# Two-layer conditioned transformer with hybrid mixer, dense FFN and eight-expert layer

A Trainium2 kernel in raw Bass, and a series of changes to it. Each change is traced through the code, then its result is given.

The kernel runs two layers over three 128-token tiles: modulated norm, input projection, attention with a gated and a convolution branch, output projection, then a dense feed-forward in layer 0 and eight routed experts in layer 1. The sync queue streams weight chunks into three `raw` slots; the scalar engine copies each to `whi`, the vector engine forms the remainder in `wlo`, and the tensor engine, except in `ada`, multiplies in three products. The gpsimd queue loads bias rows, caches and small operands. The tensor, vector and scalar engines share the eight banks of `ps`, and all engines are ordered only by counting semaphores such as `s_lo`, `s_pe`, `s_modr` and `s_cvd`. Many operations of one engine that depend on each other go through `Chain`, which waits for each to complete; others wait on a semaphore of their own, such as `s_ss`.

## The inputs

The reference program's inputs, by name, type and shape:

~~~text
x_prompt: float32 [1, 128, 1024]
x_sample: float32 [1, 256, 1024]
cache_k: float32 [1, 2, 128, 8, 64]
cache_v: float32 [1, 2, 128, 8, 64]
c: float32 [1, 1024]
c_ctx: float32 [1024]
w_ada: float32 [2, 1024, 6144]
b_ada: float32 [2, 6144]
norm_g: float32 [2, 4, 1024]
w_in: float32 [2, 1024, 2816]
w_out: float32 [2, 1024, 1024]
rpb: float32 [2, 8, 15, 31]
g_v: float32 [2, 256]
w_s: float32 [2, 4, 128, 128]
b_s: float32 [2, 4, 128]
w_conv: float32 [2, 256, 3]
w_ffn_gu: float32 [1, 1024, 5632]
w_ffn_d: float32 [1, 2816, 1024]
w_router: float32 [1, 1024, 8]
w_moe_gu: float32 [1, 8, 1024, 5632]
w_moe_d: float32 [1, 8, 2816, 1024]
~~~

## The kernel

This version passes the check below. Parts that the changes do not touch are left out, as marked.

~~~python
from contextlib import ExitStack
import concourse.bass as bass
from concourse import mybir
F32 = mybir.dt.float32
F32R = mybir.dt.float32r
I32 = mybir.dt.int32
U32 = mybir.dt.uint32
ALU = mybir.AluOpType
ACT = mybir.ActivationFunctionType
AX_X = mybir.AxisListType.X
P = 128
NT = 3
D = 1024
KT = D // P
DEPTH = 2
HD = 64
NH = 8
D_ATT, D_CM, D_CV = 512, 256, 256
D_IN = 3 * D_ATT + 2 * D_CM + 3 * D_CV
OQ, OK, OV = 0, D_ATT, 2 * D_ATT
OU = 3 * D_ATT
OVM = OU + D_CM
OB = OVM + D_CM
OC = OB + D_CV
OH = OC + D_CV
D_FF = 2816
FK = D_FF // P
NE = 8
N_MOD = 6
EPS = 1e-6
NEG = -1e30
GW = 64
KH, KW = 8, 16
NDR = 6
ROWS = 4
SCALE = HD ** -0.5
CHUNK = 2048
RAW = 3
X_AFTER = 5
SPL = 3
ADA_B = N_MOD * D // 512
WIN_B = 6
N_ADA, N_WIN, N_WOUT = 2 * ADA_B, 11, 4
GU_B = D_FF // 256
N_GU, N_WD = 2 * GU_B, FK // 2
N_FFN = N_GU + N_WD
ADA_SEQ = [0, 1, 2, 3, 4, 5, 10, 11, 6, 7, 8, 9]
HEAD = 4
ADA_IN_WIN = {w: HEAD + w - 1 for w in range(1, 1 + ADA_B - HEAD)}
ADA_IN_WD = {2 * i + 1: i for i in range(HEAD)}
# ... lines 51 to 64 left out
STREAM = stream()
PLACE = {c: n for n, c in enumerate(STREAM)}
EXP0 = len(STREAM)
assert EXP0 % RAW == 0 and N_FFN % RAW == 0
def turned(i):
    return sum(b // 2 not in (2, 5) for b in ADA_SEQ[:i + 1])
def mix_col(kt):
    return [OQ, OQ + 128, OQ + 256, OQ + 384, OU, OU + 128, OB, OB + 128][kt]
def build(nc, x_prompt, x_sample, cache_k, cache_v, c, c_ctx, w_ada, b_ada, norm_g, w_in, w_out, rpb,
          g_v, w_s, b_s, w_conv, w_ffn_gu, w_ffn_d, w_router, w_moe_gu, w_moe_d,
          y_prompt, y_sample, new_k, new_v, x_park, rpb_pad):
    with ExitStack() as ctx:
        ctx.enter_context(nc.allow_non_contiguous_dma(reason="a few small vectors go to columns"))
        def sb(name, shape, dt=F32):
            return ctx.enter_context(nc.sbuf_tensor(name, shape, dt))
        def sem(name):
            return ctx.enter_context(nc.semaphore(name))
# ... lines 82 to 159 left out
        ps = ctx.enter_context(nc.psum_tensor("ps", [P, 8, 512], F32))
# ... lines 161 to 163 left out
        s_gcol = sem("s_gcol")
        s_raw = [sem(f"s_raw{i}") for i in range(RAW)]
        s_hi = sem("s_hi")
        s_lo = sem("s_lo")
        s_pe = sem("s_pe")
        s_dv = sem("s_dv")
        s_ac = sem("s_ac")
        s_po = sem("s_po")
        s_sil = sem("s_sil")
        s_cs = sem("s_cs")
        s_brow = [sem(f"s_brow{i}") for i in range(2)]
        s_gb = sem("s_gb")
        s_modr = sem("s_modr")
        s_colmm = sem("s_colmm")
        s_modc = sem("s_modc")
        s_ss = sem("s_ss")
        s_sq = sem("s_sq")
        s_xn = sem("s_xn")
        s_tr = sem("s_tr")
        s_hf = sem("s_hf")
        s_xhi = sem("s_xhi")
        s_xlo = sem("s_xlo")
# ... lines 186 to 208 left out
        s_pv = sem("s_pv")
        s_o = sem("s_o")
        s_mt = sem("s_mt")
        s_mhi = sem("s_mhi")
        s_mlo = sem("s_mlo")
        s_y = sem("s_y")
        s_gtc = sem("s_gtc")
        s_gt = sem("s_gt")
        s_xr = sem("s_xr")
        s_sg = sem("s_sg")
        s_pm = sem("s_pm")
        s_ht = sem("s_ht")
        s_hhi = sem("s_hhi")
        s_hlo = sem("s_hlo")
        s_park = sem("s_park")
        s_back = sem("s_back")
        s_wr = sem("s_wr")
        s_bt = sem("s_bt")
        s_btc = sem("s_btc")
        s_lg = sem("s_lg")
        s_rt = sem("s_rt")
        s_rte = sem("s_rte")
        s_hot = sem("s_hot")
        s_cur = sem("s_cur")
# ... lines 233 to 247 left out
        N_CONST = 11
        SPLITS_IN_GATHER = {1: 1, 3: 2}
        GATHER_BANK = [6, 7, 0, 1, 2, 3, 4, 5]
        UNITS = [(t, h) for t in (1, 2, 0) for h in range(0, NH, 2)]
        NU = len(UNITS)
        def chunk_src(n):
            def rows(w, k):
                w = w.rearrange("(k p) n -> p k n", p=P)
                return [w[:, 0:k // 2, :], w[:, k // 2:k, :]], k
# ... lines 257 to 268 left out
        def ada_stage(l, i):
            return f if l and i < HEAD else stage
# ... lines 271 to 285 left out
            def __init__(self, eng, s):
                self.eng, self.s, self.n = eng, s, 0
            def __call__(self, ins):
                self.n += 1
                ins.then_inc(self.s, 1)
                self.eng.wait_ge(self.s, self.n)
# ... lines 292 to 307 left out
        def _(sp):
            def load(n):
                if n >= RAW:
                    sp.wait_ge(s_lo, n - RAW + 1)
                src, k = chunk_src(n)
                for to, of in zip(raw_parts(n % RAW, k), src):
                    sp.dma_start(to, of).then_inc(s_raw[n % RAW], 16)
            sp.dma_start(sil[:, :, 0], c_ctx.rearrange("(k p) -> p k", p=P)).then_inc(s_c, 16)
            sp.dma_start(sil[:, :, 1], c[0].rearrange("(k p) -> p k", p=P)).then_inc(s_c, 16)
            for n in range(X_AFTER):
                load(n)
            sp.dma_start(x[:, 0, :], x_prompt[0]).then_inc(s_x, 16)
            sp.dma_start(x[:, 1:3, :], x_sample[0].rearrange("(t p) d -> p t d", p=P)).then_inc(s_x, 16)
            for n in range(X_AFTER, EXP0):
                load(n)
            with sp.Fori(0, NE) as e:
                gu = w_moe_gu[0, bass.ds(e, 1), :, :].rearrange("e k n -> (e k) n")
                dn = w_moe_d[0, bass.ds(e, 1), :, :].rearrange("e k n -> (e k) n")
                for j in range(N_FFN):
                    sp.wait_ge(s_lo, e * N_FFN + (EXP0 + j - RAW + 1))
                    src, k = ffn_src(gu, dn, j)
                    for to, of in zip(raw_parts(j % RAW, k), src):
                        sp.dma_start(to, of).then_inc(s_raw[j % RAW], 16)
        @block.gpsimd
        def _(pool):
# ... lines 333 to 337 left out
            def clear_brow(l, i):
                chain(pool.memset(ada_stage(l, i)[:, 2, :], 0.0))
            def brow(l, i):
                if i >= 2:
                    pool.wait_ge(s_modr, ADA_B * l + i - 1)
                o = b_ada[l, 512 * ADA_SEQ[i]:512 * ADA_SEQ[i] + 512].offset
                pool.dma_start(ada_stage(l, i)[0:33:32, 2, 512 * (i % 2):512 * (i % 2) + 512],
                               bass.AP(b_ada.tensor, o, [[0, 2], [1, 512]])).then_inc(s_brow[i % 2], 16)
            def norm_row(l, j):
                pool.dma_start(stage[:, 1, :], bass.AP(norm_g.tensor, norm_g[l, j, :].offset, [[0, P], [1, D]])
                               ).then_inc(s_gb, 16)
# ... lines 349 to 376 left out
            for l in range(DEPTH):
                if l:
                    pool.wait_ge(s_tr, 2 * KT)
                    clear_brow(l, 0)
                    brow(l, 0)
# ... lines 382 to 394 left out
                pool.dma_start(rpb_pad[l], pad[0:56, :].rearrange("p (a k) -> p a k", a=1).to_broadcast([56, GW, 127])
                               ).then_inc(s_pad, 16)
                brow(l, 6)
                brow(l, 7)
                norm_row(l, 3)
                pool.wait_ge(s_pad, (16 * NH + 16) * (l + 1))
                for h in range(NH):
                    for r2 in range(2):
                        o = rpb_pad[l].offset + (7 * h + 1 - r2) * GW * 127 + GW - 1
                        pool.dma_start(bias[GW * r2:GW * r2 + GW, h, :].rearrange("p (m k) -> p m k", m=NDR),
                                       bass.AP(rpb_pad.tensor, o, [[126, GW], [GW * 127, NDR], [1, GW]])
                                       ).then_inc(s_ld[l][0], 16)
                brow(l, 8)
                pool.dma_start(gvb[:, :], bass.AP(g_v.tensor, g_v[l].offset, [[0, P], [1, D_CM]])
                               ).then_inc(s_ld[l][2], 16)
                pool.dma_start(ck[:, :], cache_k[0, l].rearrange("p h d -> p (h d)")).then_inc(s_ld[l][4], 16)
                pool.dma_start(ws[:, :, :], w_s[l].rearrange("h p q -> p h q")).then_inc(s_ld[l][1], 16)
                pool.dma_start(cv[:, :], cache_v[0, l].rearrange("p h d -> p (h d)")).then_inc(s_ld[l][5], 16)
                pool.dma_start(bs[:, :], b_s[l].rearrange("h p -> p h")).then_inc(s_ld[l][2], 16)
                for i in range(9, ADA_B):
                    brow(l, i)
                pool.wait_ge(s_modc, 2 * l + 2)
                pool.dma_start(wcb[:, :, :].rearrange("p c j -> p (c j)"),
                               bass.AP(w_conv.tensor, w_conv[l].offset, [[0, P], [1, 3 * D_CV]])
                               ).then_inc(s_ld[l][3], 16)
            pool.wait_ge(s_mlo, 2 * KT)
            pool.dma_start(wr[:, :, :], w_router[0].rearrange("(k p) e -> p k e", p=P)).then_inc(s_wr, 16)
            pool.wait_ge(s_xr, 9)
            pool.dma_start(x_park.rearrange("(t p) d -> p t d", p=P), x[:, :, :]).then_inc(s_park, 16)
            chain(pool.memset(ones[:, :], 1.0))
            chain(pool.memset(before[:, :], 1.0))
            pool.affine_select(out=before[:, :], in_=before[:, :], compare_op=ALU.is_gt, fill=0.0, base=0,
                               pattern=[[1, P]], channel_multiplier=-1).then_inc(s_tri, 1)
            pool.wait_ge(s_ga, NE * KT)
            pool.wait_ge(s_park, 16)
            pool.dma_start(x[:, :, :], x_park.rearrange("(t p) d -> p t d", p=P)).then_inc(s_back, 16)
        @block.scalar
        def _(act):
            chain = Chain(act, s_ac)
            state = {"n": 0}
            def split(n, j=None):
                s = (n if j is None else j) % SPL
                if j is None:
                    act.wait_ge(s_raw[s], 32 * (n // RAW + 1))
                    if n >= SPL:
                        act.wait_ge(s_pe, n - SPL + 1)
                else:
                    e = n
                    act.wait_ge(s_raw[s], e * (32 * N_FFN // RAW) + 32 * ((EXP0 + j) // RAW + 1))
                    act.wait_ge(s_pe, e * N_FFN + (EXP0 + j - SPL + 1))
                act.activation(whi[s][:, :], raw[s][:, :], ACT.Copy).then_inc(s_hi, 1)
            def upto(n):
                while state["n"] <= min(n, EXP0 + 2):
                    split(state["n"])
                    state["n"] += 1
            def rms(r, t, src, junk, width):
                act.activation(junk, src, ACT.Square, accum_out=ss[:, r, t:t + 1]).then_inc(s_ss, 1)
                act.wait_ge(s_ss, NT * r + t + 1)
                act.activation(rs[:, r, t:t + 1], ss[:, r, t:t + 1], ACT.Sqrt, bias=eps[:, 0:1], scale=1.0 / width
                               ).then_inc(s_sq, 1)
            def norm(s, l, half, n_next):
# ... lines 456 to 466 left out
                for kt in range(KT):
                    act.wait_ge(s_tr, KT * s + kt + 1)
                    p6 = ps[:, 6 + kt % 2, :]
                    sh, sc = modc[:, 2 * half, kt, :], modc[:, 2 * half + 1, kt, :]
                    act.activation(hf[:, kt, 0:P], p6[:, 0:P], ACT.Identity, bias=sh[:, 0:1], scale=sc[:, 0:1])
                    ins = act.activation(hf[:, kt, P:3 * P], p6[:, P:3 * P], ACT.Identity,
                                         bias=sh[:, 1:2], scale=sc[:, 1:2])
                    ins.then_inc(s_hf, 1)
            def residual(s, l, half):
                r = 5 * l + 2 + 2 * half
                flat = hf[:, :, :].rearrange("p a n -> p (a n)")
                for t in range(NT):
                    if s == 3:
                        act.wait_ge(s_acc, NT * NE + t + 1)
                        src = f[:, t, :]
                    else:
                        if t < NT - 1:
                            act.wait_ge(s_y, 2 * s + t + 1)
                        else:
                            last = ("wout", l, N_WOUT - 1) if half == 0 else ("ffn", 0, N_FFN - 1)
                            act.wait_ge(s_pe, PLACE[last] + 1)
                        src = ps[:, 2 * t:2 * t + 2, :].rearrange("p a n -> p (a n)")
                    rms(r, t, src, flat[:, D * t:D * t + D] if s < 3 else junk[:, :], D)
            def gates(s):
                for i in range(4):
                    act.wait_ge(s_gt, 4 * s + i + 1)
                    act.activation(f[:, i // 2, 512 * (i % 2):512 * (i % 2) + 512], ps[:, 6 + i % 2, :], ACT.Copy
                                   ).then_inc(s_gtc, 1)
# ... lines 495 to 504 left out
            def gate_up(T, k, e=None):
# ... lines 506 to 511 left out
                for b in range(GU_B):
# ... lines 513 to 515 left out
                    else:
                        act.wait_ge(s_pe, e * N_FFN + (EXP0 + 2 * b + 2))
                    if b:
                        act.wait_ge(s_ht, k * 2 * GU_B + 2 * b)
# ... lines 520 to 533 left out
            def gather_next(T, e):
                gather(T, e, SPLITS_IN_GATHER)
            def expert(T, e):
# ... lines 537 to 544 left out
                with act.If(e < NE - 1):
                    split(e + 1, 0)
                act.wait_ge(s_pe, e * N_FFN + (EXP0 + N_FFN))
                for t in range(T):
                    ins = act.activation(yhi[:, t, :], ps[:, 2 * t:2 * t + 2, :].rearrange("p a n -> p (a n)"),
# ... lines 550 to 552 left out
            for l in range(DEPTH):
                norm(2 * l, l, 0, PLACE["win", l, 0] + 1)
                for b in range(WIN_B):
                    n = PLACE["win", l, min(2 * b + 1, N_WIN - 1)]
                    upto(n + 2)
                    w = 512 if b < 5 else 256
                    for t in range(NT):
# ... lines 560 to 562 left out
                            act.wait_ge(s_pe, n + 1)
                        act.activation(pr[:, t, 512 * b:512 * b + w], ps[:, 2 * t + b % 2, 0:w], ACT.Copy
                                       ).then_inc(s_pr, 1)
                    if b == 2:
                        act.wait_ge(s_pr, NT * WIN_B * l + 9)
                        act.dma_start(new_k[0, l].rearrange("p h d -> p (h d)"), pr[:, 0, OK:OK + D_ATT]
                                      ).then_inc(s_kv, 16)
                        act.dma_start(new_v[0, l].rearrange("p h d -> p (h d)"), pr[:, 0, OV:OV + D_ATT]
                                      ).then_inc(s_kv, 16)
                    if b == 4:
                        act.wait_ge(s_pr, NT * WIN_B * l + 12)
                        act.activation(pr[:, :, OU:OU + 512], pr[:, :, OU:OU + 512], ACT.Gelu_apprx_tanh
                                       ).then_inc(s_gel, 1)
                        act.wait_ge(s_gel, l + 1)
                        for t in range(NT):
                            rms(5 * l + 1, t, pr[:, t, OVM:OVM + D_CM], f[:, t, 0:D_CM], D_CM)
                for i in range(0, 9, 2):
                    act.wait_ge(s_qk, 9 * l + i + 1)
                    if i == 8:
                        dst, w = ckT[:, :, :].rearrange("p a n -> p (a n)"), 4 * P
                    else:
                        dst, w = (qT if i < 4 else kT)[:, i % 4, :], NT * P
                    act.activation(dst, ps[:, 6 + i % 2, 0:w], ACT.Copy).then_inc(s_qka, 1)
                def exp(u):
                    w = P if UNITS[u][0] == 0 else NT * P
# ... lines 588 to 609 left out
                n = PLACE["wout", l, N_WOUT - 1] + 2
                upto(n - 1)
                gates(2 * l)
                upto(n)
                act.wait_ge(s_kv, 32 * (l + 1))
                residual(2 * l, l, 0)
                norm(2 * l + 1, l, 1, n)
                if l == 0:
                    gate_up(NT, 0)
                    ahead(N_FFN - 1, None)
                    gates(1)
                    upto(PLACE["win", 1, 0] + 1)
                    residual(1, 0, 1)
            act.wait_ge(s_rt, 1)
            act.activation(ge[:, :, 1], ge[:, :, 0], ACT.Exp).then_inc(s_rte, 1)
            act.wait_ge(s_park, 16)
            for i in range(6):
                act.wait_ge(s_bt, i + 1)
                t, h = divmod(i, 2)
                act.activation(x[:, t, 512 * h:512 * h + 512], ps[:, 6 + i % 2, :], ACT.Copy).then_inc(s_btc, 1)
            upto(EXP0 + 2)
            act.wait_ge(s_nt, 1)
            T0 = act.value_load(ntile[0:1, 0:1], min_val=0, max_val=3)
            by_tiles(act, T0, gather, 0)
            with act.Fori(0, NE) as e:
                T = act.value_load(ntile[0:1, bass.ds(e, 1)], min_val=0, max_val=3)
                next_T = act.value_load(ntile[0:1, bass.ds(e + 1, 1)], min_val=0, max_val=3)
                by_tiles(act, T, expert, e)
                by_tiles(act, next_T, gather_next, e + 1, lambda: None)
            residual(3, 1, 1)
# ... lines 640 to 645 left out
        def _(dve):
            chain = Chain(dve, s_dv)
            state = {"n": 0}
            def split(n, j=None):
                s = (n if j is None else j) % SPL
                if j is None:
                    dve.wait_ge(s_hi, n + 1)
                else:
                    dve.wait_ge(s_hi, n * N_FFN + (EXP0 + j + 1))
                dve.tensor_tensor(wlo[s][:, :], raw[s][:, :], whi[s][:, :].bitcast(F32), ALU.subtract
                                  ).then_inc(s_lo, 1)
            def upto(n):
                while state["n"] <= min(n, EXP0 + 2):
                    split(state["n"])
                    state["n"] += 1
            def inverse_rms(r, t):
                dve.wait_ge(s_sq, NT * r + t + 1)
                chain(dve.reciprocal(rs[:, r, t:t + 1], rs[:, r, t:t + 1]))
# ... lines 664 to 669 left out
            def ada(l, i):
                n = PLACE["ada", l, 2 * i + 1]
                upto(n + 2)
                dve.wait_ge(s_pe, n + 1)
                dve.wait_ge(s_brow[i % 2], 16 * (ADA_B // 2 * l + i // 2 + 1))
                mod, h = divmod(ADA_SEQ[i], 2)
                st = ada_stage(l, i)
# ... lines 677 to 682 left out
                else:
                    if i >= 2:
                        dve.wait_ge(s_colmm, turned(ADA_B) * l + turned(i - 2))
                    dve.tensor_tensor(st[:, 0, 512 * (i % 2):512 * (i % 2) + 512], ps[:, 6, :], row, ALU.add
                                      ).then_inc(s_modr, 1)
            def mod_columns(l, half):
                dve.wait_ge(s_colmm, turned(ADA_B) * l + HEAD * (half + 1))
                dve.wait_ge(s_gcol, 16 * 2 * DEPTH)
                m = 2 * half
                src = [ps[:, 7, 16 * i:16 * i + 16].rearrange("p (k g) -> p k g", g=2) for i in (m, m + 1)]
                dve.tensor_copy(modc[:, m, :, :], src[0])
                for g in range(2):
                    ins = dve.scalar_tensor_tensor(out=modc[:, m + 1, :, g], in0=src[1][:, :, g], scalar=1.0,
                                                   in1=gcol[:, l, half, :], op0=ALU.add, op1=ALU.mult)
                ins.then_inc(s_modc, 1)
            def norm(s, l, half):
# ... lines 699 to 704 left out
                for kt in range(KT if s < 3 else 0):
                    dve.wait_ge(s_hf, KT * s + kt + 1)
                    dve.tensor_copy(xhi[:, kt, :], hf[:, kt, :]).then_inc(s_xhi, 1)
                    dve.wait_ge(s_xhi, KT * s + kt + 1)
                    dve.tensor_tensor(xlo[:, kt, :], hf[:, kt, :], xhi[:, kt, :].bitcast(F32), ALU.subtract
                                      ).then_inc(s_xlo, 1)
            def residual(s, l, half):
                r = 5 * l + 2 + 2 * half
                for t in range(NT):
                    g = min(t, 1)
                    inverse_rms(r, t)
                    if s == 3:
                        dve.wait_ge(s_gt, 12 + g + 1)
                        dve.wait_ge(s_back, 16)
                        y, z1 = f[:, t, :], f[:, t, :]
                        gate = ps[:, 2 * g:2 * g + 2, :].rearrange("p a n -> p (a n)")
                    else:
                        dve.wait_ge(s_gtc, 4 * s + 4)
                        y, z1 = ps[:, 2 * t:2 * t + 2, :].rearrange("p a n -> p (a n)"), f[:, 2, :]
                        gate = f[:, g, :]
                    chain(dve.scalar_tensor_tensor(out=z1, in0=y, scalar=rs[:, r, t:t + 1], in1=gate,
                                                   op0=ALU.mult, op1=ALU.mult))
                    dve.tensor_tensor(x[:, t, :], x[:, t, :], z1, ALU.add).then_inc(s_xr, 1)
# ... lines 728 to 771 left out
            def gather_next(T, e):
                gather(T, e, SPLITS_IN_GATHER)
# ... lines 774 to 786 left out
            for l in range(DEPTH):
# ... lines 788 to 821 left out
                ins.then_inc(s_cm, 1)
                def convolve():
                    dve.wait_ge(s_sh, l + 1)
                    dve.wait_ge(s_ld[l][3], 16)
                    dve.wait_ge(s_z, l + 1)
                    def tap(j):
                        return wcb[:, :, j].rearrange("p (a c) -> p a c", a=1).to_broadcast([P, NT, D_CV])
                    yc, yt = pr[:, :, OC:OC + D_CV], pr[:, :, OH:OH + D_CV]
                    yb = pr[:, :, OB:OB + D_CV]
                    chain(dve.tensor_tensor(yc, z[:, :, :], tap(1), ALU.mult))
                    chain(dve.tensor_tensor(yt, ps[:, 4:7, 0:256], tap(0), ALU.mult))
                    chain(dve.tensor_tensor(yc, yc, yt, ALU.add))
                    chain(dve.tensor_tensor(yt, ps[:, 4:7, 256:512], tap(2), ALU.mult))
                    chain(dve.tensor_tensor(yc, yc, yt, ALU.add))
                    dve.tensor_tensor(yb, yb, yc, ALU.mult).then_inc(s_cvd, 1)
                dve.wait_ge(s_bias, l + 1)
                def soft(u):
                    t, h = UNITS[u]
                    s, b = u % 4, 2 * (u % 2)
                    dve.wait_ge(s_sc, NU * l + u + 1)
                    if u >= 4:
                        dve.wait_ge(s_pt, NU * l + u - 3)
                    if t == 0:
                        w = P
                        chain(dve.tensor_scalar(pS[:, s, :, 0:P], ps[:, b:b + 2, 0:P], SCALE, None, ALU.mult))
                    else:
                        w = NT * P
                        m0 = 2 - 2 * (t - 1)
                        dve.scalar_tensor_tensor(out=pS[:, s, :, 0:256], in0=ps[:, b:b + 2, 0:256], scalar=SCALE,
                                                 in1=bias[:, h:h + 2, GW * m0:GW * (m0 + 4)],
                                                 op0=ALU.mult, op1=ALU.add)
                        chain(dve.tensor_scalar(pS[:, s, :, 256:384], ps[:, b:b + 2, 256:384], SCALE, None,
                                                ALU.mult))
                    chain(dve.tensor_reduce(nm[:, s, 0, :], pS[:, s, :, 0:w], AX_X, ALU.max))
                    dve.tensor_scalar(nm[:, s, 1, :], nm[:, s, 0, :], -1.0, None, ALU.mult).then_inc(s_sm, 1)
                def out(u):
                    t, h = UNITS[u]
                    s = u % 4
                    dve.wait_ge(s_pv, NU * l + u + 1)
                    chain(dve.reciprocal(rden[:, s, :], den[:, s, :]))
                    dve.tensor_tensor(pr[:, t, 64 * h:64 * h + 128].rearrange("p (a d) -> p a d", a=2),
                                      ps[:, 6 + u % 2, 0:128].rearrange("p (a d) -> p a d", a=2),
                                      rden[:, s, :].rearrange("p (a d) -> p a d", d=1).to_broadcast([P, 2, HD]),
                                      ALU.mult).then_inc(s_o, 1)
                for u in range(NU + 3):
                    if u < NU:
                        soft(u)
                    if u == 1:
                        convolve()
                    if u >= 3:
                        out(u - 3)
                for kt in range(KT):
                    dve.wait_ge(s_mhi, KT * l + kt + 1)
                    dve.tensor_tensor(xlo[:, kt, :], ps[:, 6 + kt % 2, 0:384], xhi[:, kt, :].bitcast(F32),
                                      ALU.subtract).then_inc(s_mlo, 1)
                upto(PLACE["wout", l, N_WOUT - 1] + 2)
                residual(2 * l, l, 0)
                norm(2 * l + 1, l, 1)
                if l == 0:
                    dve.wait_ge(s_cvd, 1)
                    build_cs()
                    gate_up(NT, 0)
                    for j in range(N_GU, N_FFN):
                        ahead(j, None)
                        if j - N_GU in ADA_IN_WD:
                            ada(1, ADA_IN_WD[j - N_GU])
                        if j - N_GU == max(ADA_IN_WD):
                            mod_columns(1, 0)
                    upto(PLACE["win", 1, 0] + 1)
                    residual(1, 0, 1)
            dve.wait_ge(s_tr, 4 * KT)
            for t in range(NT):
                dve.memset(f[:, t, :], 0.0).then_inc(s_acc, 1)
            dve.wait_ge(s_lg, 1)
            chain(dve.tensor_copy(lg[:, :, :], ps[:, 0:NT, 0:NE]))
            for t in range(NT):
                ins = dve.max(m8[:, t, :], lg[:, t, :])
            chain(ins)
            dve.tensor_tensor(ge[:, :, 0], m8[:, :, 1], m8[:, :, 0], ALU.subtract).then_inc(s_rt, 1)
            for t in range(NT):
                ins = dve.max_index(ix[:, t, :], m8[:, t, :], lg[:, t, :])
            chain(ins)
# ... lines 904 to 908 left out
            chain(dve.memset(rt[:, NE, :, :], 0.0))
            dve.tensor_tensor(by_expert[:, 2], hot[:, :, :], hot1[:, :, :], ALU.add).then_inc(s_hot, 1)
            dve.wait_ge(s_rte, 1)
            chain(dve.tensor_scalar(ge[:, :, 2], ge[:, :, 1], 1.0, None, ALU.add))
            chain(dve.reciprocal(ge[:, :, 2], ge[:, :, 2]))
            chain(dve.tensor_tensor(ge[:, :, 3], ge[:, :, 1], ge[:, :, 2], ALU.mult))
            chain(dve.tensor_tensor(hot[:, :, :], hot[:, :, :], ge[:, :, 2:3].to_broadcast([P, NT, NE]), ALU.mult))
            chain(dve.tensor_tensor(hot1[:, :, :], hot1[:, :, :], ge[:, :, 3:4].to_broadcast([P, NT, NE]), ALU.mult))
            chain(dve.tensor_tensor(by_expert[:, 0], hot[:, :, :], hot1[:, :, :], ALU.add))
            upto(EXP0 + 2)
            dve.wait_ge(s_pos, 1)
            chain(dve.tensor_copy(by_expert[:, 1], ps[:, 0:NT, 64:64 + NE]))
            chain(dve.memset(ntile[:, :], 0))
            chain(dve.tensor_scalar(cnt[:, :], ps[:, 3, 0:NE], float(P), None, ALU.is_gt))
            chain(dve.tensor_scalar(lg[:, 0, :], ps[:, 3, 0:NE], float(2 * P), 1.0, ALU.is_gt, ALU.add))
            dve.tensor_tensor(ntile[:, 0:NE], cnt[:, :], lg[:, 0, :], ALU.add).then_inc(s_nt, 1)
            choose(0)
            dve.wait_ge(s_nt, 1)
            T0 = dve.value_load(ntile[0:1, 0:1], min_val=0, max_val=3)
            by_tiles(dve, T0, gather, 0)
            with dve.Fori(0, NE) as e:
                T = dve.value_load(ntile[0:1, bass.ds(e, 1)], min_val=0, max_val=3)
# ... lines 931 to 936 left out
                for t in range(NT):
                    dve.wait_ge(s_scm, e * NT + t + 1)
                    dve.scalar_tensor_tensor(out=f[:, t, :], in0=ps[:, 2 * t:2 * t + 2, :].rearrange("p a n -> p (a n)"),
                                             scalar=gate_e[:, t:t + 1], in1=f[:, t, :], op0=ALU.mult, op1=ALU.add
                                             ).then_inc(s_acc, 1)
            residual(3, 1, 1)
        @block.tensor
        def _(pe):
            def pe_done(ins):
                ins.then_inc(s_pe, 1)
            def three(out, a_hi, a_lo, w_hi, w_lo, start, stop):
                pe.matmul(out, a_hi, w_hi, start=start, stop=False)
                pe.matmul(out, a_hi, w_lo, start=False, stop=False)
                return pe.matmul(out, a_lo, w_hi, start=False, stop=stop)
            def halves(n, k):
                return (whi[n % SPL][:, :].rearrange("p (k n) -> p k n", k=k),
                        wlo[n % SPL][:, :].rearrange("p (k n) -> p k n", k=k))
            def ada_turn(l, i):
# ... lines 955 to 957 left out
                m = [0, 1, None, 2, 3][mod]
                pe.wait_ge(s_modr, ADA_B * l + i + 1)
                for j in range(4):
                    o = 16 * m + 2 * (4 * h + j)
# ... lines 962 to 965 left out
            def ada(l, i):
                if i == 0:
                    pe.wait_ge(s_cs, l + 1)
                if i:
                    pe.wait_ge(s_modr, ADA_B * l + i)
                for h in range(2):
                    n = PLACE["ada", l, 2 * i + h]
# ... lines 973 to 983 left out
            def logits(kt):
# ... lines 985 to 987 left out
                if kt == KT - 1:
                    ins.then_inc(s_lg, 1)
            def norm(s):
                for kt in range(KT):
                    if kt == 1 and s % 2 == 0:
                        pe.wait_ge(s_modc, s + 1)
                    if kt >= 2:
                        pe.wait_ge(s_hf, KT * s + kt - 1)
                    for t in range(NT):
                        if kt == 0:
                            pe.wait_ge(s_xn, NT * s + t + 1)
                        ins = pe.transpose(ps[:, 6 + kt % 2, P * t:P * t + P], f[:, t, P * kt:P * kt + P], ident[:, :])
                    ins.then_inc(s_tr, 1)
                    if s == 3 and kt >= 2:
                        if kt == 2:
                            pe.wait_ge(s_wr, 16)
                        logits(kt - 2)
                if s == 3:
                    for kt in (KT - 2, KT - 1):
                        pe.wait_ge(s_hf, KT * s + kt + 1)
                        logits(kt)
            def win(l):
# ... lines 1010 to 1033 left out
            def mixer(l):
# ... lines 1035 to 1040 left out
                for i in range(9):
                    if i >= 2:
                        pe.wait_ge(s_qka if i % 2 == 0 else s_qkd, (5 if i % 2 == 0 else 4) * l + i // 2)
                    if i == 8:
                        pe.wait_ge(s_ld[l][4], 16)
# ... lines 1046 to 1052 left out
                pe.wait_ge(s_vn, l + 1)
                pe.wait_ge(s_wst, l + 1)
                pe.wait_ge(s_pr, NT * WIN_B * (l + 1))
                for t in range(NT):
                    for h in range(4):
                        ins = pe.matmul(ps[:, t, 64 * h:64 * h + 64], wsT[:, h, :],
                                        pr[:, t, OVM + 64 * h:OVM + 64 * h + 64], start=True, stop=True)
                ins.then_inc(s_mix, 1)
                pe.wait_ge(s_z, l + 1)
                pe.wait_ge(s_qka, 5 * (l + 1))
                for t in range(NT):
                    near = [(0, 0, t), (1, 256, t)]
                    if t == 1:
                        near.append((3, 256, 2))
                    if t == 2:
                        near.insert(1, (2, 0, 1))
                    for i, o, src in near:
                        start = i < 2
                        stop = not ((t == 1 and i == 1) or (t == 2 and i == 0))
                        ins = pe.matmul(ps[:, 4 + t, o:o + 256], shift[:, i, :], z[:, src, :], start=start, stop=stop)
                ins.then_inc(s_sh, 1)
                pe.wait_ge(s_qka, 5 * (l + 1))
                pe.wait_ge(s_qkd, 4 * (l + 1))
                pe.wait_ge(s_cm, l + 1)
                pe.wait_ge(s_ld[l][5], 16)
                def score(u):
                    t, h = UNITS[u]
                    j = h // 2
                    if u >= 2:
                        pe.wait_ge(s_sm, NU * l + u - 1)
                    for a in range(2):
                        o = ps[:, 2 * (u % 2) + a, :]
                        r = slice(64 * a, 64 * a + 64)
                        q = qT[r, j, P * t:P * t + P]
                        if t == 0:
                            ins = pe.matmul(o[:, 0:P], q, kT[r, j, 0:P], start=True, stop=True)
                        else:
                            pe.matmul(o[:, 0:256], q, kT[r, j, P:3 * P], start=True, stop=True)
                            ins = pe.matmul(o[:, 256:384], q, ckT[r, j, :], start=True, stop=True)
                    ins.then_inc(s_sc, 1)
                def turn(u):
                    pe.wait_ge(s_ex, NU * l + u + 1)
                    if u >= 1:
                        pe.wait_ge(s_ptc, NU * l + u)
                    for a in range(2):
                        for j in range(1 if UNITS[u][0] == 0 else NT):
                            ins = pe.transpose(ps[:, 4 + a, P * j:P * j + P], pS[:, u % 4, a, P * j:P * j + P],
                                               ident[:, :])
                    ins.then_inc(s_pt, 1)
# ... lines 1102 to 1108 left out
                        vs = [pr[:, 0, OV + o:OV + o + 64]] if t == 0 else [
                            pr[:, 1, OV + o:OV + o + 64], pr[:, 2, OV + o:OV + o + 64], cv[:, o:o + 64]]
                        for j, v in enumerate(vs):
                            ins = pe.matmul(ps[:, 6 + u % 2, 64 * a:64 * a + 64], pT[:, u % 2, a, P * j:P * j + P], v,
                                            start=(j == 0), stop=(j == len(vs) - 1))
                    ins.then_inc(s_pv, 1)
                for u in range(NU + 3):
                    if u < NU:
                        score(u)
                    if u == 2:
                        pe.wait_ge(s_cvd, l + 1)
                    if 2 <= u < NU + 2:
                        turn(u - 2)
                    if u >= 3:
                        value(u - 3)
                pe.wait_ge(s_o, NU * (l + 1))
                for kt in range(KT):
                    if kt >= 2:
                        pe.wait_ge(s_mlo, KT * l + kt - 1)
                    o = mix_col(kt)
                    for t in range(NT):
# ... lines 1130 to 1150 left out
            def wout(l):
                def wait(q):
                    pe.wait_ge(s_lo, PLACE["wout", l, q] + 1)
                    pe.wait_ge(s_mlo, KT * l + 2 * q + 2)
                def between(q):
                    if q == 2:
                        pe.wait_ge(s_mlo, KT * (l + 1))
                        gates(2 * l, gate_m)
                down(NT, xhi, xlo, lambda q: PLACE["wout", l, q], KT, wait, s_y, between)
            def gates(s, gate):
                for i in range(4):
                    if i >= 2:
                        pe.wait_ge(s_gtc, 4 * s + i - 1)
                    ins = pe.matmul(ps[:, 6 + i % 2, :], selb[:, i // 2, :],
                                    gate[:, 512 * (i % 2):512 * (i % 2) + 512], start=True, stop=True)
                    ins.then_inc(s_gt, 1)
            def last_gates():
                pe.wait_ge(s_acc, NT * NE + NT)
                for g in range(2):
                    for h in range(2):
# ... lines 1171 to 1173 left out
            def turn(T, k, b):
                pe.wait_ge(s_pm, k * GU_B + b + 1)
                for i in range(2):
                    if b:
                        pe.wait_ge(s_hlo, k * 2 * GU_B + 2 * (b - 1) + i + 1)
                    for t in range(T):
                        ins = pe.transpose(ps[:, 6 + i, P * t:P * t + P], pg[:, t, P * i:P * i + P], ident[:, :])
                    ins.then_inc(s_ht, 1)
            def gate_up(T, k, e=None):
                def wait_lo(j):
                    if e is None:
                        pe.wait_ge(s_lo, PLACE["ffn", 0, j] + 1)
                    else:
                        pe.wait_ge(s_lo, e * N_FFN + (EXP0 + j + 1))
                def place(j):
                    return PLACE["ffn", 0, j] if e is None else j
                for b in range(GU_B):
# ... lines 1191 to 1196 left out
                    for h in range(2):
                        wait_lo(2 * b + h)
                        hi, lo = halves(place(2 * b + h), 4)
                        for t in range(T):
                            if e is not None and b == 0 and h == 0:
                                pe.wait_ge(s_acc, e * NT + t + 1)
                            for kk in range(4):
                                kt = 4 * h + kk
# ... lines 1205 to 1210 left out
            def project(T, k, e=None):
                def wait(q):
                    if e is None:
                        pe.wait_ge(s_lo, PLACE["ffn", 0, N_GU + q] + 1)
                    else:
                        pe.wait_ge(s_lo, e * N_FFN + (EXP0 + N_GU + q + 1))
                    pe.wait_ge(s_hlo, k * 2 * GU_B + 2 * q + 2)
                def between(q):
                    if q == 0:
                        turn(T, k, GU_B - 1)
                    if e is None and q in ADA_IN_WD:
                        if q == min(ADA_IN_WD):
                            pe.wait_ge(s_hlo, 2 * GU_B)
                        ada(1, ADA_IN_WD[q])
                    if e is None and q == max(ADA_IN_WD) + 1:
                        pe.wait_ge(s_modc, 3)
                        gates(1, gate_f)
                def even_banks():
                    pe.wait_ge(s_pm, (k + 1) * GU_B)
                if e is None:
                    down(T, hhi, hlo, lambda q: PLACE["ffn", 0, N_GU + q], FK, wait, s_y, between,
                         even_banks)
                else:
                    down(T, hhi, hlo, lambda q: N_GU + q, FK, wait, None, between, even_banks)
# ... lines 1235 to 1254 left out
            def scatter(T, e):
                pe.wait_ge(s_acc, e * NT + NT)
                pe.wait_ge(s_ylo, e + 1)
                for i in range(NT):
# ... lines 1259 to 1271 left out
                mixer(l)
                wout(l)
                norm(2 * l + 1)
                if l == 0:
                    pe.wait_ge(s_xlo, KT * 2)
                    gate_up(NT, 0)
                    project(NT, 0)
            for i in range(6):
                t, h = divmod(i, 2)
                if i >= 2:
                    pe.wait_ge(s_btc, i - 1)
                for j in range(4):
                    ins = pe.transpose(ps[:, 6 + i % 2, P * j:P * j + P], hf[:, 4 * h + j, P * t:P * t + P], ident[:, :])
                ins.then_inc(s_bt, 1)
            pe.wait_ge(s_hot, 1)
            pe.wait_ge(s_tri, 1)
            for t in range(NT):
                for i in range(t + 1):
                    pe.matmul(ps[:, t, 64:64 + NE], ones[:, :] if i < t else before[:, :], rt[:, 0:NE, 2, i],
                              start=(i == 0), stop=(i == t))
            for t in range(NT):
                ins = pe.matmul(ps[:, 3, 0:NE], ones[:, :], rt[:, 0:NE, 2, t], start=(t == 0), stop=(t == NT - 1))
            ins.then_inc(s_pos, 1)
            pe.wait_ge(s_btc, 6)
# ... lines 1296 to 1298 left out
            with pe.Fori(0, NE) as e:
                T = pe.value_load(ntile[0:1, bass.ds(e, 1)], min_val=0, max_val=3)
# ... lines 1301 to 1305 left out
_INS = ['x_prompt', 'x_sample', 'cache_k', 'cache_v', 'c', 'c_ctx', 'w_ada', 'b_ada', 'norm_g', 'w_in', 'w_out',
        'rpb', 'g_v', 'w_s', 'b_s', 'w_conv', 'w_ffn_gu', 'w_ffn_d', 'w_router', 'w_moe_gu', 'w_moe_d']
_OUTS = [(1, P, D), (1, 2 * P, D), (1, DEPTH, P, NH, HD), (1, DEPTH, P, NH, HD)]
def kernel(**inputs):
# ... lines 1310 to 1314 left out
    for name in _INS:
        a = _np.ascontiguousarray(inputs[name])
        arrays[f"in_{name}_dram"] = a
        args.append(nc.dram_tensor(f"in_{name}_dram", a.shape, mybir.dt.from_np(a.dtype), kind="ExternalInput").ap())
    for i, shape in enumerate(_OUTS):
        args.append(nc.dram_tensor(f"out_{i}_dram", shape, F32, kind="ExternalOutput").ap())
    args.append(nc.dram_tensor("x_park", (NT * P, D), F32, kind="Internal").ap())
    args.append(nc.dram_tensor("rpb_pad", (DEPTH, 7 * NH, GW, 127), F32, kind="Internal").ap())
# ... lines 1323 to 1326 left out
~~~

## The check

Each version is built for the chip and then run in the instruction-level simulator with its race detector on. The run must end, and the outputs must be finite and agree with the reference within bounds. A version can fail by a data race (a PSUM bank conflict among them), a semaphore race, a deadlock, NaN or inf, wrong values, a read of memory that it has not written, or a refusal by the build. The simulator fills memory that was never written with NaN and refuses most reads of bytes that still belong to an earlier tile.

## Change 1, to the kernel above

~~~diff
--- before.py
+++ after.py
@@ -36,7 +36,6 @@
 SCALE = HD ** -0.5
 CHUNK = 2048
 RAW = 3
-X_AFTER = 5
 SPL = 3
 ADA_B = N_MOD * D // 512
 WIN_B = 6
@@ -171,8 +170,10 @@
         s_po = sem("s_po")
         s_sil = sem("s_sil")
         s_cs = sem("s_cs")
+        s_brz = sem("s_brz")
         s_brow = [sem(f"s_brow{i}") for i in range(2)]
         s_gb = sem("s_gb")
+        s_ada = sem("s_ada")
         s_modr = sem("s_modr")
         s_colmm = sem("s_colmm")
         s_modc = sem("s_modc")
@@ -215,11 +216,13 @@
         s_gtc = sem("s_gtc")
         s_gt = sem("s_gt")
         s_xr = sem("s_xr")
+        s_gu = sem("s_gu")
         s_sg = sem("s_sg")
         s_pm = sem("s_pm")
         s_ht = sem("s_ht")
         s_hhi = sem("s_hhi")
         s_hlo = sem("s_hlo")
+        s_yf = sem("s_yf")
         s_park = sem("s_park")
         s_back = sem("s_back")
         s_wr = sem("s_wr")
@@ -314,11 +317,13 @@
                     sp.dma_start(to, of).then_inc(s_raw[n % RAW], 16)
             sp.dma_start(sil[:, :, 0], c_ctx.rearrange("(k p) -> p k", p=P)).then_inc(s_c, 16)
             sp.dma_start(sil[:, :, 1], c[0].rearrange("(k p) -> p k", p=P)).then_inc(s_c, 16)
-            for n in range(X_AFTER):
+            for n in range(RAW):
+                load(n)
+            for n in range(RAW, 5):
                 load(n)
             sp.dma_start(x[:, 0, :], x_prompt[0]).then_inc(s_x, 16)
             sp.dma_start(x[:, 1:3, :], x_sample[0].rearrange("(t p) d -> p t d", p=P)).then_inc(s_x, 16)
-            for n in range(X_AFTER, EXP0):
+            for n in range(5, EXP0):
                 load(n)
             with sp.Fori(0, NE) as e:
                 gu = w_moe_gu[0, bass.ds(e, 1), :, :].rearrange("e k n -> (e k) n")
@@ -1059,7 +1064,6 @@
                                         pr[:, t, OVM + 64 * h:OVM + 64 * h + 64], start=True, stop=True)
                 ins.then_inc(s_mix, 1)
                 pe.wait_ge(s_z, l + 1)
-                pe.wait_ge(s_qka, 5 * (l + 1))
                 for t in range(NT):
                     near = [(0, 0, t), (1, 256, t)]
                     if t == 1:
@@ -1069,11 +1073,12 @@
                     for i, o, src in near:
                         start = i < 2
                         stop = not ((t == 1 and i == 1) or (t == 2 and i == 0))
-                        ins = pe.matmul(ps[:, 4 + t, o:o + 256], shift[:, i, :], z[:, src, :], start=start, stop=stop)
+                        ins = pe.matmul(ps[:, 3 + t, o:o + 256], shift[:, i, :], z[:, src, :], start=start, stop=stop)
                 ins.then_inc(s_sh, 1)
                 pe.wait_ge(s_qka, 5 * (l + 1))
                 pe.wait_ge(s_qkd, 4 * (l + 1))
                 pe.wait_ge(s_cm, l + 1)
+                pe.wait_ge(s_cvd, l + 1)
                 pe.wait_ge(s_ld[l][5], 16)
                 def score(u):
                     t, h = UNITS[u]
~~~

The change inlines `X_AFTER`, declares four semaphores, drops the `s_qka` wait ahead of the shift matmuls, points them at `ps[:, 3 + t]`, and adds a wait on `s_cvd` before the scores. Two things are to be checked: whether the banks of `ps` that the shift matmuls write are those `convolve` reads, and whether `s_cvd` can reach `l + 1` before `score(0)` is issued.

The shift matmuls for `t` 0, 1 and 2 now write `ps[:, 3 + t, o:o + 256]`, banks 3, 4 and 5. `convolve` still reads `ps[:, 4:7, 0:256]` and `ps[:, 4:7, 256:512]`, banks 4, 5 and 6. Tile 0 would be paired with tile 1's product, and tile 2 with bank 6, which no shift matmul writes. That is a fault in the values, but it needs `convolve` to run.

`s_cvd` is raised in one place, the last `tensor_tensor` of `convolve`. The vector engine calls `convolve` at `u == 1`, after `soft(0)` and `soft(1)`. In layer 0 `soft(0)` first waits for `s_sc` at 1, and only the end of `score` raises `s_sc`.

On the tensor engine `score(0)` stands behind the new `pe.wait_ge(s_cvd, l + 1)`. So the tensor engine holds with `s_cvd` at 0 of 1, the vector engine holds with `s_sc` at 0 of 1, and each missing increment sits behind the other wait. The engines stop before a wrong bank is read.

Verdict: it deadlocks.

Result: the version deadlocked.

~~~text
DeadlockException: Deadlock detected!
simulate(): machine quiescent with 26 timeline(s) still parked — deadlock:
  core 0 I-1286: parked on DeviceAcquire { device: Engine { engine: Activation, component: WAIT_STAGE }, role: OTHER, parts: DeviceParts { mask: 65535, mode: 0 } }
  core 0 I-1286: parked on SemWait { wait: SyncWait { sync_type: semaphore, id: 160, ant_name: Some("s_sm"), wait_mode: sem_ge_imm, wait_value: Some(1), wait_reg: None }, receive_overhead_ns: 8 }
  core 0 I-1287: parked on DeviceAcquire { device: Engine { engine: Activation, component: WAIT_STAGE }, role: OTHER, parts: DeviceParts { mask: 65535, mode: 0 } }
  core 0 I-1289: parked on DeviceAcquire { device: Engine { engine: Activation, component: WAIT_STAGE }, role: OTHER, parts: DeviceParts { mask: 65535, mode: 0 } }
[cut]
~~~

## Change 2, to the kernel above

~~~diff
--- before.py
+++ after.py
@@ -1074,6 +1074,7 @@
                 pe.wait_ge(s_qka, 5 * (l + 1))
                 pe.wait_ge(s_qkd, 4 * (l + 1))
                 pe.wait_ge(s_cm, l + 1)
+                pe.wait_ge(s_cvd, l + 1)
                 pe.wait_ge(s_ld[l][5], 16)
                 def score(u):
                     t, h = UNITS[u]
@@ -1115,8 +1116,6 @@
                 for u in range(NU + 3):
                     if u < NU:
                         score(u)
-                    if u == 2:
-                        pe.wait_ge(s_cvd, l + 1)
                     if 2 <= u < NU + 2:
                         turn(u - 2)
                     if u >= 3:
@@ -1278,11 +1277,18 @@
                     project(NT, 0)
             for i in range(6):
                 t, h = divmod(i, 2)
+                pe.wait_ge(s_hf, KT * 4)
                 if i >= 2:
                     pe.wait_ge(s_btc, i - 1)
                 for j in range(4):
                     ins = pe.transpose(ps[:, 6 + i % 2, P * j:P * j + P], hf[:, 4 * h + j, P * t:P * t + P], ident[:, :])
                 ins.then_inc(s_bt, 1)
+            pe.wait_ge(s_wr, 16)
+            for t in range(NT):
+                for kt in range(KT):
+                    ins = pe.matmul(ps[:, t, 0:NE], hf[:, kt, P * t:P * t + P], wr[:, kt, :],
+                                    start=(kt == 0), stop=(kt == KT - 1))
+            ins.then_inc(s_lg, 1)
             pe.wait_ge(s_hot, 1)
             pe.wait_ge(s_tri, 1)
             for t in range(NT):
~~~

The change moves the tensor engine's `s_cvd` wait from `u == 2` to before the scores, and adds an `s_hf` wait and a second set of router matmuls raising `s_lg`. Two things are to be checked: whether `s_cvd` can reach `l + 1` before any `score` runs, and whether the added matmuls' writes to `ps[:, t, 0:NE]` are ordered against the vector engine's copy into `lg`.

`s_cvd` has one increment per layer, `dve.tensor_tensor(yb, yb, yc, ALU.mult).then_inc(s_cvd, 1)` at the end of `convolve`. The vector engine makes that call at `u == 1`, behind `soft(0)` and `soft(1)`, and in layer 0 `soft(0)` opens with a wait for `s_sc` at 1. Only the last matmul of a `score` call raises `s_sc`. The tensor engine now meets `pe.wait_ge(s_cvd, l + 1)` before the loop that calls `score(0)`. It holds with `s_cvd` at 0 of 1, the vector engine holds with `s_sc` at 0 of 1, and neither increment can be issued.

The added router matmuls follow the six transposes, the last of which waits for `s_btc` at 4. The scalar engine raises `s_btc` only after `act.wait_ge(s_rt, 1)`. `s_rt` comes after `chain(dve.tensor_copy(lg[:, :, :], ps[:, 0:NT, 0:NE]))`, and `Chain` waits for that copy to complete. The second writes are therefore ordered behind the read. Execution never gets there, because layer 0's mixer has already deadlocked.

Verdict: it deadlocks.

Result: the version deadlocked.

~~~text
DeadlockException: Deadlock detected!
simulate(): machine quiescent with 26 timeline(s) still parked — deadlock:
  core 0 I-1286: parked on DeviceAcquire { device: Engine { engine: Activation, component: WAIT_STAGE }, role: OTHER, parts: DeviceParts { mask: 65535, mode: 0 } }
  core 0 I-1286: parked on SemWait { wait: SyncWait { sync_type: semaphore, id: 158, ant_name: Some("s_sm"), wait_mode: sem_ge_imm, wait_value: Some(1), wait_reg: None }, receive_overhead_ns: 8 }
  core 0 I-1287: parked on DeviceAcquire { device: Engine { engine: Activation, component: WAIT_STAGE }, role: OTHER, parts: DeviceParts { mask: 65535, mode: 0 } }
  core 0 I-1289: parked on DeviceAcquire { device: Engine { engine: Activation, component: WAIT_STAGE }, role: OTHER, parts: DeviceParts { mask: 65535, mode: 0 } }
[cut]
~~~

## Change 3, to the kernel above

~~~diff
--- before.py
+++ after.py
@@ -36,7 +36,6 @@
 SCALE = HD ** -0.5
 CHUNK = 2048
 RAW = 3
-X_AFTER = 5
 SPL = 3
 ADA_B = N_MOD * D // 512
 WIN_B = 6
@@ -171,8 +170,10 @@
         s_po = sem("s_po")
         s_sil = sem("s_sil")
         s_cs = sem("s_cs")
+        s_brz = sem("s_brz")
         s_brow = [sem(f"s_brow{i}") for i in range(2)]
         s_gb = sem("s_gb")
+        s_ada = sem("s_ada")
         s_modr = sem("s_modr")
         s_colmm = sem("s_colmm")
         s_modc = sem("s_modc")
@@ -215,11 +216,13 @@
         s_gtc = sem("s_gtc")
         s_gt = sem("s_gt")
         s_xr = sem("s_xr")
+        s_gu = sem("s_gu")
         s_sg = sem("s_sg")
         s_pm = sem("s_pm")
         s_ht = sem("s_ht")
         s_hhi = sem("s_hhi")
         s_hlo = sem("s_hlo")
+        s_yf = sem("s_yf")
         s_park = sem("s_park")
         s_back = sem("s_back")
         s_wr = sem("s_wr")
@@ -314,11 +317,13 @@
                     sp.dma_start(to, of).then_inc(s_raw[n % RAW], 16)
             sp.dma_start(sil[:, :, 0], c_ctx.rearrange("(k p) -> p k", p=P)).then_inc(s_c, 16)
             sp.dma_start(sil[:, :, 1], c[0].rearrange("(k p) -> p k", p=P)).then_inc(s_c, 16)
-            for n in range(X_AFTER):
+            for n in range(RAW):
+                load(n)
+            for n in range(RAW, 5):
                 load(n)
             sp.dma_start(x[:, 0, :], x_prompt[0]).then_inc(s_x, 16)
             sp.dma_start(x[:, 1:3, :], x_sample[0].rearrange("(t p) d -> p t d", p=P)).then_inc(s_x, 16)
-            for n in range(X_AFTER, EXP0):
+            for n in range(5, EXP0):
                 load(n)
             with sp.Fori(0, NE) as e:
                 gu = w_moe_gu[0, bass.ds(e, 1), :, :].rearrange("e k n -> (e k) n")
@@ -404,23 +409,21 @@
                         pool.dma_start(bias[GW * r2:GW * r2 + GW, h, :].rearrange("p (m k) -> p m k", m=NDR),
                                        bass.AP(rpb_pad.tensor, o, [[126, GW], [GW * 127, NDR], [1, GW]])
                                        ).then_inc(s_ld[l][0], 16)
-                brow(l, 8)
+                    if h % 2:
+                        brow(l, 8 + h // 2)
                 pool.dma_start(gvb[:, :], bass.AP(g_v.tensor, g_v[l].offset, [[0, P], [1, D_CM]])
                                ).then_inc(s_ld[l][2], 16)
                 pool.dma_start(ck[:, :], cache_k[0, l].rearrange("p h d -> p (h d)")).then_inc(s_ld[l][4], 16)
                 pool.dma_start(ws[:, :, :], w_s[l].rearrange("h p q -> p h q")).then_inc(s_ld[l][1], 16)
                 pool.dma_start(cv[:, :], cache_v[0, l].rearrange("p h d -> p (h d)")).then_inc(s_ld[l][5], 16)
                 pool.dma_start(bs[:, :], b_s[l].rearrange("h p -> p h")).then_inc(s_ld[l][2], 16)
-                for i in range(9, ADA_B):
-                    brow(l, i)
                 pool.wait_ge(s_modc, 2 * l + 2)
                 pool.dma_start(wcb[:, :, :].rearrange("p c j -> p (c j)"),
                                bass.AP(w_conv.tensor, w_conv[l].offset, [[0, P], [1, 3 * D_CV]])
                                ).then_inc(s_ld[l][3], 16)
-            pool.wait_ge(s_mlo, 2 * KT)
-            pool.dma_start(wr[:, :, :], w_router[0].rearrange("(k p) e -> p k e", p=P)).then_inc(s_wr, 16)
             pool.wait_ge(s_xr, 9)
             pool.dma_start(x_park.rearrange("(t p) d -> p t d", p=P), x[:, :, :]).then_inc(s_park, 16)
+            pool.dma_start(wr[:, :, :], w_router[0].rearrange("(k p) e -> p k e", p=P)).then_inc(s_wr, 16)
             chain(pool.memset(ones[:, :], 1.0))
             chain(pool.memset(before[:, :], 1.0))
             pool.affine_select(out=before[:, :], in_=before[:, :], compare_op=ALU.is_gt, fill=0.0, base=0,
~~~

The change inlines `X_AFTER`, declares four semaphores, issues `brow(l, 8)` to `brow(l, 11)` in the loop of the `bias` loads, and moves the `wr` load behind the `x_park` store. Two things are to be checked: whether the `s_modr` counts those `brow` calls wait for are reached without any load queued behind them, and whether `s_wr` can reach 16 without anything that follows `logits`.

`brow(l, i)` waits for `s_modr` at `ADA_B * l + i - 1`: 7, 8, 9 and 10 in layer 0 for rows 8 to 11, and 12 more in layer 1. `ada` adds one per row, so row `i` needs the passes up to row `i - 2`. Rows 6 and 7 are issued before the `bias` loads, row 8 at `h` 1 and row 9 at `h` 3, ahead of the calls at `h` 5 and 7. The printed waits of `ada` are on weights (`s_hi`, `s_pe`), `s_brow` and `s_colmm` on the vector engine and on `s_cs` and `s_modr` on the tensor engine, none on `s_ld`. By `ADA_IN_WIN` rows 4 to 11 go with chunks 1 to 8 of the input projection, ahead of the mixer that reads the loads queued behind these calls. Each count is fed from ahead in the queue.

The `wr` load now follows `pool.wait_ge(s_xr, 9)`. `residual` adds three counts a call, so the ninth ends the call for `s` = 2, before the tensor engine's `norm(3)` waits for `s_wr`. That count also lies behind `s_mlo` at 16: `wout(1)` waits for it, the scalar engine's `residual` waits for `wout`'s last chunk by `s_pe`, and `s_sq` carries it to the vector engine. Dropping the `s_mlo` wait loses no ordering.

Verdict: it passes the check.

Result: the version passed the check.

## Change 4, to the kernel above

~~~diff
--- before.py
+++ after.py
@@ -569,7 +569,7 @@
                                       ).then_inc(s_kv, 16)
                         act.dma_start(new_v[0, l].rearrange("p h d -> p (h d)"), pr[:, 0, OV:OV + D_ATT]
                                       ).then_inc(s_kv, 16)
-                    if b == 4:
+                    if b == 3:
                         act.wait_ge(s_pr, NT * WIN_B * l + 12)
                         act.activation(pr[:, :, OU:OU + 512], pr[:, :, OU:OU + 512], ACT.Gelu_apprx_tanh
                                        ).then_inc(s_gel, 1)
@@ -620,13 +620,13 @@
                     gates(1)
                     upto(PLACE["win", 1, 0] + 1)
                     residual(1, 0, 1)
-            act.wait_ge(s_rt, 1)
-            act.activation(ge[:, :, 1], ge[:, :, 0], ACT.Exp).then_inc(s_rte, 1)
             act.wait_ge(s_park, 16)
             for i in range(6):
                 act.wait_ge(s_bt, i + 1)
                 t, h = divmod(i, 2)
                 act.activation(x[:, t, 512 * h:512 * h + 512], ps[:, 6 + i % 2, :], ACT.Copy).then_inc(s_btc, 1)
+            act.wait_ge(s_rt, 1)
+            act.activation(ge[:, :, 1], ge[:, :, 0], ACT.Exp).then_inc(s_rte, 1)
             upto(EXP0 + 2)
             act.wait_ge(s_nt, 1)
             T0 = act.value_load(ntile[0:1, 0:1], min_val=0, max_val=3)
~~~

The change runs the Gelu and its `rms` calls at `b == 3` instead of `b == 4`, and moves the router's Exp after the six copies into `x`. Two things are to be checked: whether all of `pr[:, :, OU:OU + 512]` is written once `s_pr` reaches `NT * WIN_B * l + 12`, and whether the six `s_bt` counts are reached without `s_rte`.

Block `b` of the projection copies fills `pr[:, t, 512 * b:512 * b + w]`, and `OU` is 3 * 512 = 1536, so `pr[:, :, OU:OU + 512]` is exactly block 3. Each copy adds one to `s_pr`, three a block and 18 a layer. At the foot of `b == 3` twelve copies of the layer have been issued, and `act.wait_ge(s_pr, NT * WIN_B * l + 12)` holds until all have completed. The waits that follow, on `s_gel` and `s_ss`, are for counts the scalar engine raises itself. The `rms` calls write junk into `f`, whose transposes ended before `norm` passed its last `s_tr` wait.

On the tensor engine transposes 0 and 1 have no `s_btc` wait, and transpose `i` from 2 on waits for `i - 1`, raised by copy `i - 2`. The copies wait for `s_park` and `s_bt` only, so the six counts alternate to the end. `s_rte` has one printed waiter, the vector engine, which raises `s_rt` and `s_hot` first. The position matmuls wait for `s_hot`, which follows the copy into `lg`.

Verdict: it passes the check.

Result: the version passed the check.

## Change 5, on top of change 3

This one passes the check and is taken as given; a later change starts from it.

~~~diff
--- before.py
+++ after.py
@@ -409,21 +409,23 @@
                         pool.dma_start(bias[GW * r2:GW * r2 + GW, h, :].rearrange("p (m k) -> p m k", m=NDR),
                                        bass.AP(rpb_pad.tensor, o, [[126, GW], [GW * 127, NDR], [1, GW]])
                                        ).then_inc(s_ld[l][0], 16)
-                    if h % 2:
-                        brow(l, 8 + h // 2)
+                brow(l, 8)
                 pool.dma_start(gvb[:, :], bass.AP(g_v.tensor, g_v[l].offset, [[0, P], [1, D_CM]])
                                ).then_inc(s_ld[l][2], 16)
                 pool.dma_start(ck[:, :], cache_k[0, l].rearrange("p h d -> p (h d)")).then_inc(s_ld[l][4], 16)
                 pool.dma_start(ws[:, :, :], w_s[l].rearrange("h p q -> p h q")).then_inc(s_ld[l][1], 16)
                 pool.dma_start(cv[:, :], cache_v[0, l].rearrange("p h d -> p (h d)")).then_inc(s_ld[l][5], 16)
                 pool.dma_start(bs[:, :], b_s[l].rearrange("h p -> p h")).then_inc(s_ld[l][2], 16)
+                for i in range(9, ADA_B):
+                    brow(l, i)
                 pool.wait_ge(s_modc, 2 * l + 2)
                 pool.dma_start(wcb[:, :, :].rearrange("p c j -> p (c j)"),
                                bass.AP(w_conv.tensor, w_conv[l].offset, [[0, P], [1, 3 * D_CV]])
                                ).then_inc(s_ld[l][3], 16)
+            pool.wait_ge(s_mlo, 2 * KT)
+            pool.dma_start(wr[:, :, :], w_router[0].rearrange("(k p) e -> p k e", p=P)).then_inc(s_wr, 16)
             pool.wait_ge(s_xr, 9)
             pool.dma_start(x_park.rearrange("(t p) d -> p t d", p=P), x[:, :, :]).then_inc(s_park, 16)
-            pool.dma_start(wr[:, :, :], w_router[0].rearrange("(k p) e -> p k e", p=P)).then_inc(s_wr, 16)
             chain(pool.memset(ones[:, :], 1.0))
             chain(pool.memset(before[:, :], 1.0))
             pool.affine_select(out=before[:, :], in_=before[:, :], compare_op=ALU.is_gt, fill=0.0, base=0,
~~~

## Change 6, to the kernel above

~~~diff
--- before.py
+++ after.py
@@ -318,7 +318,7 @@
                 load(n)
             sp.dma_start(x[:, 0, :], x_prompt[0]).then_inc(s_x, 16)
             sp.dma_start(x[:, 1:3, :], x_sample[0].rearrange("(t p) d -> p t d", p=P)).then_inc(s_x, 16)
-            for n in range(X_AFTER, EXP0):
+            for n in range(RAW, EXP0):
                 load(n)
             with sp.Fori(0, NE) as e:
                 gu = w_moe_gu[0, bass.ds(e, 1), :, :].rearrange("e k n -> (e k) n")
@@ -404,15 +404,14 @@
                         pool.dma_start(bias[GW * r2:GW * r2 + GW, h, :].rearrange("p (m k) -> p m k", m=NDR),
                                        bass.AP(rpb_pad.tensor, o, [[126, GW], [GW * 127, NDR], [1, GW]])
                                        ).then_inc(s_ld[l][0], 16)
-                brow(l, 8)
+                    if h % 2:
+                        brow(l, 8 + h // 2)
                 pool.dma_start(gvb[:, :], bass.AP(g_v.tensor, g_v[l].offset, [[0, P], [1, D_CM]])
                                ).then_inc(s_ld[l][2], 16)
                 pool.dma_start(ck[:, :], cache_k[0, l].rearrange("p h d -> p (h d)")).then_inc(s_ld[l][4], 16)
                 pool.dma_start(ws[:, :, :], w_s[l].rearrange("h p q -> p h q")).then_inc(s_ld[l][1], 16)
                 pool.dma_start(cv[:, :], cache_v[0, l].rearrange("p h d -> p (h d)")).then_inc(s_ld[l][5], 16)
                 pool.dma_start(bs[:, :], b_s[l].rearrange("h p -> p h")).then_inc(s_ld[l][2], 16)
-                for i in range(9, ADA_B):
-                    brow(l, i)
                 pool.wait_ge(s_modc, 2 * l + 2)
                 pool.dma_start(wcb[:, :, :].rearrange("p c j -> p (c j)"),
                                bass.AP(w_conv.tensor, w_conv[l].offset, [[0, P], [1, 3 * D_CV]])
~~~

The change starts the second weight-load loop at `RAW` instead of `X_AFTER`, and issues `brow(l, 8)` to `brow(l, 11)` in the loop of the `bias` loads. Two things are to be checked: whether each chunk enters `raw` once, so that the `s_raw` counts in `split` name the right chunk, and whether the `s_modr` counts those `brow` calls wait for are reached without any load queued behind them.

`for n in range(X_AFTER):` loads chunks 0 to 4, and `for n in range(RAW, EXP0):` starts again at 3, so chunks 3 and 4 are loaded twice. Chunk 3 goes to slot 0 in two parts of 16 counts. `s_raw[0]` is to reach 32 with chunk 0, 64 with chunk 3 and 96 with the repeat. Both loads of chunk 3 wait only for `s_lo` at 1, which shows that chunk 0 landed, at 32, and was split.

No wait covers 48 or 64 before the repeat writes the same bytes. The Trainium skill's page "DMA: Bandwidth & Descriptors" states that a later descriptor of one queue may finish its write before an earlier one, so the shared sync queue gives no order. The two writes race. The repeated bytes are equal, but the count is not harmless: `split(6)` waits for 96, which the repeat supplies without chunk 6.

The `brow` calls wait for 7, 8, 9 and 10 in layer 0. They need rows 6 to 9, each issued ahead of its dependent call, so this place holds.

Verdict: it fails with a data race.

Result: the version failed with a data race.

~~~text
RaceCondition: Single-core race (core 0)
WRITE(raw0) without proper synchronization with prior op WRITE(raw0) that updates s_raw0 to 48, but this WRITE only waited on s_raw0 >= 32. Both are SDMA packets (numbered per (queue, engine) ring, over the whole run, in the order their producers registered them): prior is packets on HWDGE queue of SP (qSPDynamicHW) engines 0,1,2,3,4,5,6,7,8,9,10,11,12,13,14,15 (#8 on engine 0); current is packets on HWDGE queue of SP (qSPDynamicHW) engines 0,1,2,3,4,5,6,7,8,9,10,11,12,13,14,15 (#14 on engine 0): same ring (engine 0), but no packet from #8 up to (not including) #14 carries DMB or WB, and a bit [cut]
[cut]
~~~

## Change 7, on top of change 5

~~~diff
--- before.py
+++ after.py
@@ -871,8 +871,6 @@
                 for u in range(NU + 3):
                     if u < NU:
                         soft(u)
-                    if u == 1:
-                        convolve()
                     if u >= 3:
                         out(u - 3)
                 for kt in range(KT):
@@ -894,9 +892,6 @@
                             mod_columns(1, 0)
                     upto(PLACE["win", 1, 0] + 1)
                     residual(1, 0, 1)
-            dve.wait_ge(s_tr, 4 * KT)
-            for t in range(NT):
-                dve.memset(f[:, t, :], 0.0).then_inc(s_acc, 1)
             dve.wait_ge(s_lg, 1)
             chain(dve.tensor_copy(lg[:, :, :], ps[:, 0:NT, 0:NE]))
             for t in range(NT):
@@ -920,7 +915,6 @@
             chain(dve.tensor_tensor(hot[:, :, :], hot[:, :, :], ge[:, :, 2:3].to_broadcast([P, NT, NE]), ALU.mult))
             chain(dve.tensor_tensor(hot1[:, :, :], hot1[:, :, :], ge[:, :, 3:4].to_broadcast([P, NT, NE]), ALU.mult))
             chain(dve.tensor_tensor(by_expert[:, 0], hot[:, :, :], hot1[:, :, :], ALU.add))
-            upto(EXP0 + 2)
             dve.wait_ge(s_pos, 1)
             chain(dve.tensor_copy(by_expert[:, 1], ps[:, 0:NT, 64:64 + NE]))
             chain(dve.memset(ntile[:, :], 0))
~~~

The change removes from the vector engine the call of `convolve`, the zeroing of `f` with its `s_acc` increments, and the `upto(EXP0 + 2)` before the `s_pos` wait. Two things are to be checked: whether `s_cvd` reaches the counts that `mixer` and the vector engine wait for, and whether `f` holds zeros and `s_acc` stands at `NT` before the first expert's results are accumulated.

`convolve` holds the only increment of `s_cvd`, and the removed lines held its only call, so the count stays at 0. In layer 0's `mixer` the tensor engine issues `score(0)`, `score(1)` and `score(2)`, then meets `pe.wait_ge(s_cvd, l + 1)` at `u == 2`, a wait for 1. Everything behind it, `turn(0)` and `score(3)` included, is never issued.

The vector engine finishes `soft(0)` to `soft(2)`. `soft(3)` waits for `s_sc` at 4, which stands at 3, so the vector engine stops too, ahead of its own `dve.wait_ge(s_cvd, 1)`. No queued instruction anywhere can raise `s_cvd`, and the machine comes to rest.

The removed `memset` lines supplied the first `NT` = 3 counts of `s_acc` and the zeros in `f`. The remaining increments follow each expert's accumulation, yet for `e` = 0 `gate_up` waits for 1 and `scatter` for 3 before that accumulation. This is a second deadlock, over a stale `f`. The experts and the removed `upto(EXP0 + 2)` come after both layers, so the wait in layer 0 is met first.

Verdict: it deadlocks.

Result: the version deadlocked.

~~~text
DeadlockException: Deadlock detected!
simulate(): machine quiescent with 18 timeline(s) still parked — deadlock:
  The program has branches, so an instruction said to be still to come may never run.
  Core 0: PE is stuck at I-6554 (EventSemaphore, just before ke
~~~
